# A change to a kernel

A Trainium2 kernel in raw Bass. Each change is traced through the code before it is run; then its result is given, and at the end why.

## The inputs

From the reference program:

~~~python
D_MODEL = 1024
BATCH = 1
SEQ = 512
DEPTH = 2
GRID_W = 64
CTX_LEN = 256
N_MIXERS = 2
HEAD_DIM = 64
N_Q_HEADS = D_MODEL // HEAD_DIM
N_KV_HEADS = N_Q_HEADS // 4
GQA_GROUP = N_Q_HEADS // N_KV_HEADS
Q_DIM = N_Q_HEADS * HEAD_DIM
KV_DIM = N_KV_HEADS * HEAD_DIM
WINDOW = 128
ATTN_BLOCK = 128
ROPE_THETA = 10000.0
ROPE_AXIS_DIM = HEAD_DIM // 2
CONV_WIDTH = 3
D_FF_DENSE = 2816
N_EXPERTS = 8
TOP_K = 2
D_FF_EXPERT = 3584
MOE_BLOCK = 128
LN_EPS = 1e-5
MASK_VALUE = -1e30
DEEPNORM_ALPHA = (2 * DEPTH) ** 0.25
DEEPNORM_BETA = (8 * DEPTH) ** -0.25
N_ATTN_LAYERS = (DEPTH + N_MIXERS - 1) // N_MIXERS
N_CONV_LAYERS = DEPTH // N_MIXERS
N_DENSE_LAYERS = (DEPTH + 1) // 2
N_MOE_LAYERS = DEPTH // 2
kernel_name = 'hybrid_window_gqa_shortconv_moe_dit'
_drawn_inputs = setup_inputs
def setup_inputs(seed: int = 0) -> dict:
    key = jax.random.key(seed)
    ks = jax.random.split(key, 22)
    D = D_MODEL
    def nrm(k, shape, scale):
        return jax.random.normal(k, shape, jnp.float32) * scale
    return {
        'x': nrm(ks[0], (BATCH, SEQ, D), 1.0),
        'c': nrm(ks[1], (BATCH, D), 1.0),
        'ctx': nrm(ks[2], (BATCH, CTX_LEN, D), 1.0),
        'c_ctx': nrm(ks[3], (D,), 1.0),
        'w_mod': nrm(ks[4], (DEPTH, D, 6 * D), 0.5 * D ** -0.5),
        'b_mod': nrm(ks[5], (DEPTH, 6 * D), 0.01),
        'ln_g': 1.0 + nrm(ks[6], (DEPTH, 2, D), 0.02),
        'ln_b': nrm(ks[7], (DEPTH, 2, D), 0.02),
        'attn_w_qkv': nrm(ks[8], (N_ATTN_LAYERS, D, Q_DIM + 2 * KV_DIM), D ** -0.5),
        'attn_w_o': nrm(ks[9], (N_ATTN_LAYERS, Q_DIM, D), Q_DIM ** -0.5 * DEEPNORM_BETA),
        'attn_sink': nrm(ks[10], (N_ATTN_LAYERS, N_Q_HEADS), 0.5),
        'conv_w_in': nrm(ks[11], (N_CONV_LAYERS, D, 3 * D), D ** -0.5),
        'conv_w': nrm(ks[12], (N_CONV_LAYERS, CONV_WIDTH, D), CONV_WIDTH ** -0.5),
        'conv_w_out': nrm(ks[13], (N_CONV_LAYERS, D, D), D ** -0.5 * DEEPNORM_BETA),
        'ffn_w1': nrm(ks[14], (N_DENSE_LAYERS, D, D_FF_DENSE), D ** -0.5),
        'ffn_w3': nrm(ks[15], (N_DENSE_LAYERS, D, D_FF_DENSE), D ** -0.5),
        'ffn_w2': nrm(ks[16], (N_DENSE_LAYERS, D_FF_DENSE, D), D_FF_DENSE ** -0.5 * DEEPNORM_BETA),
        'moe_router': nrm(ks[17], (N_MOE_LAYERS, D, N_EXPERTS), D ** -0.5),
        'moe_w1': nrm(ks[18], (N_MOE_LAYERS, N_EXPERTS, D, D_FF_EXPERT), D ** -0.5),
        'moe_w3': nrm(ks[19], (N_MOE_LAYERS, N_EXPERTS, D, D_FF_EXPERT), D ** -0.5),
        'moe_w2': nrm(ks[20], (N_MOE_LAYERS, N_EXPERTS, D_FF_EXPERT, D), D_FF_EXPERT ** -0.5 * DEEPNORM_BETA),
    }
def setup_inputs(seed=0):
    import zlib
    import numpy as np
    out = dict(_drawn_inputs(seed))
    spreads = {}
    factors = {'ctx': 6.689, 'c_ctx': 3.238, 'b_mod': 6.411, 'attn_sink': 64.0}
    for name, (base, spread) in spreads.items():
        noise = np.random.default_rng([zlib.crc32(name.encode()), seed]).standard_normal(out[name].shape)
        drawn = base * np.exp(spread * noise) if base else spread * noise
        out[name] = __import__('jax').numpy.asarray(drawn.astype(out[name].dtype))
    for name, factor in factors.items():
        out[name] = (out[name] * factor).astype(out[name].dtype)
    return out
~~~

## The kernel

This version passes the check below. Parts that the changes do not touch are left out, as marked.

~~~python
from contextlib import ExitStack, contextmanager
import concourse.bass as bass
from concourse import mybir
F32 = mybir.dt.float32
F32R = mybir.dt.float32r
I32 = mybir.dt.int32
U32 = mybir.dt.uint32
ALU = mybir.AluOpType
ACT = mybir.ActivationFunctionType
AX = mybir.AxisListType
P = 128
D = 1024
KD = D // P
T = 512
CTX = 256
HD = 64
NH = 16
NKV = 4
FF = 2816
NE = 8
FE = 3584
UNIT = 2048
BLK = 128
NBLK = T // BLK
WIN = 3 * BLK
NKEY = CTX + WIN
FF_PARTS = (8, 6, 8)
GROUPS = FE // 512
CAP = 256
MAX_OVER = 2 * T // (CAP + 1)
N_ROWS = (NE + MAX_OVER) * CAP
ALPHA = 4 ** 0.25
EPS = 1e-5
SCALE = HD ** -0.5
MASKED = -1e30
DOWN6 = ([0, 1], [2, 3, 4], [5, 6, 7])
ATT_STEPS = 3 * NH
SEGMENTS = [
# ... lines 39 to 41 left out
N_PRE = sum(n * b for _, n, b in SEGMENTS)
SLOT = {2: (0, 1), 3: (0, 1, 2), 4: (0, 1, 2, 1)}
MOD_A = 8
MOD_E = 12
MOD_B = 4
N_MODB = 7
MOD_AT = {"dn0": 0, "up1": 1, "dn1": 2, "up2": 3, "dn2": 4, "conv": 5, "co": 6}
SM = {}
# ... lines 50 to 54 left out
N_SM = _o
RC = {"ones": (0, 128), "upper": (128, 256), "iota": (256, 264), "base": (264, 272)}
N_RC = 272
class Turns:
    def __init__(self):
        self.at, self.levels = {}, []
    def n(self, key):
        v = self.at.get(key, 0) + 1
        self.at[key] = v
        for i, per in self.levels:
            if per.get(key):
                v = i * per[key] + v
        return v
    def skip(self, key, k):
        self.at[key] = self.at.get(key, 0) + k
    def last(self, key):
        self.skip(key, -1)
        return self.n(key)
    @contextmanager
    def loop(self, eng, count, per, start=0):
        before = dict(self.at)
        with eng.Fori(start, start + count) if isinstance(count, int) else eng.Fori(0, count) as i:
            self.levels.append((i - start if start else i, per))
            yield i
            self.levels.pop()
        for key in set(per) | set(self.at):
            did = self.at.get(key, 0) - before.get(key, 0)
            assert did == per.get(key, 0), (key, did, per.get(key, 0))
            if isinstance(count, int):
                self.at[key] = before.get(key, 0) + count * did
def program(nc, small, xT_in, ctxT_in, rope, maskin, rconst, lnrow, w_mod, w_pre, w_moe, out):
    with ExitStack() as ctx:
        def sem(name):
            return ctx.enter_context(nc.semaphore(name))
        base = 16512
        limit = 229344
        cur = [base]
        def put(name, shape, dt, at=None):
            size = 4
            for s in shape[1:]:
                size *= s
            off = cur[0] if at is None else at
            t = nc.alloc_sbuf_tensor_at(name, shape, dt, offset=off)
            if at is None:
                cur[0] += size
                assert cur[0] <= limit, (name, cur[0])
            else:
                assert at + size <= limit, (name, at + size)
            return t
        RAW = [put(f"raw{i}", [P, UNIT], F32) for i in range(4)]
        o_hi = cur[0]
        HI = [put(f"hi{i}", [P, UNIT], F32R) for i in range(3)]
        o_lo = cur[0]
        LO = [put(f"lo{i}", [P, UNIT], F32R) for i in range(3)]
        o_xz = cur[0]
        XZ = put("xz", [P, KD, T], F32)
        o_ah = cur[0]
        AH = put("ah", [P, KD, T], F32R)
        o_al = cur[0]
        AL = put("al", [P, KD, T], F32R)
        SMALL = put("small", [P, N_SM], F32)
        MOD = put("mod", [P, 2, 2 * 48], F32)
        COEF = put("coef", [P, 4, 4, KD], F32)
        CG = put("cg", [P, KD], F32)
        SILC = put("silc", [P, KD, 2], F32)
        IDR = put("idr", [P, P], F32R)
        NRM = put("nrm", [P, NH], F32)
        NM = put("nm", [P, NH], F32)
        LSUM = put("lsum", [P, NH], F32)
        ES = put("es", [P, NH], F32)
        RS = put("rs", [P, NH], F32)
        NSINK = put("nsink", [P, NH], F32)
        CWG = put("cwg", [P, 3, 2], F32)
        cur[0] = (cur[0] + 31) // 32 * 32
        r2 = cur[0]
        Q = put("q", [P, KD, T], F32, r2)
        CX = put("cx", [P, KD, CTX], F32, r2)
        K = put("k", [P, 2, T + 2 * BLK], F32, r2 + 16384)
        VH = put("vh", [P, NBLK + 2, 256], F32R, r2 + 22528)
        VL = put("vl", [P, NBLK + 2, 256], F32R, r2 + 28672)
        KCH = put("kch", [P, 2, CTX], F32R, r2 + 34816)
        KCL = put("kcl", [P, 2, CTX], F32R, r2 + 36864)
        VCH = put("vch", [P, 2, 256], F32R, r2 + 38912)
        VCL = put("vcl", [P, 2, 256], F32R, r2 + 40960)
        MASK = put("mask", [P, NBLK, 2 * BLK], F32R, r2 + 43008)
        o = r2 + 47104
        CXH = put("cxh", [P, KD, CTX], F32R, o)
        CXL = put("cxl", [P, KD, CTX], F32R, o + 8192)
        COS = put("cos", [P, T], F32, o + 16384)
        SIN = put("sin", [P, T], F32, o + 18432)
        ROT = put("rot", [P, T], F32, o + 20480)
        MASKF = put("maskf", [P, NBLK, 2 * BLK], F32, o)
        QSH = put("qsh", [P, KD, BLK], F32R, o)
        QSL = put("qsl", [P, KD, BLK], F32R, o + 4096)
        KSH = put("ksh", [P, 2, WIN], F32R, o + 8192)
        KSL = put("ksl", [P, 2, WIN], F32R, o + 11264)
        VSH = put("vsh", [P, 3, 256], F32R, o + 14336)
        VSL = put("vsl", [P, 3, 256], F32R, o + 17408)
        PR = [put(f"pr{i}", [P, NKEY], F32, o + 20480 + 2560 * i) for i in range(3)]
        PTH = [put(f"pth{i}", [P, 5, 2, BLK], F32R, o_hi + 8192 + 5120 * i) for i in range(2)]
        PTL = [put(f"ptl{i}", [P, 5, 2, BLK], F32R, at) for i, at in enumerate((o_hi + 8192 + 10240, o_lo + 8192))]
        FH = put("fh", [P, KD, T], F32R, r2)
        FL = put("fl", [P, KD, T], F32R, r2 + 16384)
        SG = [put(f"sg{i}", [P, T], F32, r2 + 32768 + 2048 * i) for i in range(2)]
        CS = put("cs", [P, 2, T], F32, r2 + 32768)
        UP = put("up", [P, 2, T + 2], F32, r2 + 36864)
        YC = put("yc", [P, 2, T], F32, r2 + 40992)
        o = limit // 32 * 32 - 18432
        ZS = put("zs", [P, T], F32, o)
        QS = put("qs", [P, T], F32, o + 2048)
        M2 = put("m2", [P, T], F32, o + 4096)
        VAR = put("var", [P, T], F32, o + 6144)
        RSTD = put("rstd", [P, T], F32, o + 8192)
        SQ = [put(f"sq{i}", [P, T], F32, o + 10240 + 2048 * i) for i in range(2)]
        TMP = [put(f"tmp{i}", [P, T], F32, o + 14336 + 2048 * i) for i in range(2)]
        TM2 = put("tm2", [P, 2, T], F32, o + 14336)
        assert r2 + 47104 + 28672 <= limit and r2 + 45152 <= o
        HF = put("hf", [P, KD, T], F32, o_ah)
        HT = put("ht", [P, 4, D], F32, o_al)
        XTH = put("xth", [P, KD, CAP], F32R, o_xz)
        XTL = put("xtl", [P, KD, CAP], F32R, o_xz + 8192)
        XR = put("xr", [P, 4, D], F32, r2)
        RAW += [put(f"raw{i}", [P, UNIT], F32, r2 + 16384 + 8192 * (i - 4)) for i in (4, 5)]
        XG = put("xg", [P, 2, D], F32, r2 + 32768)
        HH = put("hh", [P, 2, 2, CAP], F32R, r2 + 40960)
        HL = put("hl", [P, 2, 2, CAP], F32R, r2 + 45056)
        SE = put("se", [P, 2, 2 * CAP], F32, r2 + 49152)
        HE = put("he", [P, 2, 2 * CAP], F32, r2 + 53248)
        RT = put("rt", [P, N_RC], F32, r2 + 45088)
        ZT = put("zt", [P, D], F32, r2 + 46176)
        MP = [put(f"mp{i}", [P, 512], F32, o_lo + 16384 + 2048 * i) for i in range(4)]
        MP += [put(f"mp{i}", [P, 512], F32, o_hi + 18432 + 2048 * (i - 4)) for i in (4, 5)]
        SILP = put("silp", [P, KD, 32], F32, o_hi + 16384)
        SEL = put("sel", [P, 2], F32, o_hi + 17408)
        MT = put("mt", [P, 4, 256], F32, r2 + 46176)
        MSB = put("msb", [P, 2 * MOD_B, 256], F32, r2 + 50272)
        o = r2 + 65536
        LG = put("lg", [P, 4, NE], F32, o + 1088)
        MX = put("mx", [P, 4, 8], F32, o + 1216)
        IX = put("ix", [P, 4, 8], U32, o + 1344)
        IXF = put("ixf", [P, 4, 2], F32, o + 1472)
        OH = put("oh", [P, 2, 4, NE], F32, o + 1504)
        MM = put("mm", [P, 4, NE], F32, o + 1760)
        DD = put("dd", [P, 4, 4], F32, o + 1888)
        PB = put("pb", [P, 4, NE], F32, o + 1952)
        PT1 = put("pt1", [P, 4, NE], F32, o + 2080)
        DF = put("df", [P, 2, 4], F32, o + 2208)
        RF = put("rf", [P, 16], F32, o + 2240)
        OV = put("ov", [P, 3, NE], F32, o + 2304)
        ADJ = put("adj", [P, NE], F32, o + 2400)
        YS = put("ys", [P, 2, D], F32, o_al)
        o = r2 + 68000 // 32 * 32
        DI = put("di", [P, 2, 4], U32, o)
        GA = put("ga", [P, 2, 4], F32, o + 32)
        RI = put("ri", [P, 16], I32, o + 64)
        assert o + 128 <= limit
        LNR = put("lnr", [P, 2, D], F32, base)
        G2R = put("g2r", [P, D], F32, base + 8192)
        DG = put("dg", [P, KD, P], F32, base + 12288)
        YG = [[put(f"yg{i}{c}", [P, D], F32, base + 16384 + 8192 * i + 4096 * c) for c in range(2)] for i in range(2)]
        ZF = [put(f"zf{i}", [P, D], F32, base + 32768 + 4096 * i) for i in range(4)]
        BST = put("bst", [P, 2, 6], F32, base + 49152)
        BAG = put("bag", [P, 4], F32, base + 49280)
        PS = ctx.enter_context(nc.psum_tensor("ps", [P, 8, 512], F32))
        xg_d = nc.dram_tensor("dispatched_x", [N_ROWS, D], F32).ap()
        yg_d = nc.dram_tensor("expert_y", [N_ROWS, D], F32).ap()
        small_in, xin, cxin, rope_in, mask_in, rc_in, lnr_in = map(sem, (
            "small_in", "x_in", "ctx_in", "rope_in", "mask_in", "routing_const_in", "lnrow_in"))
# ... lines 223 to 227 left out
        modw_in, pool_step, mod_sums = sem("w_mod_in"), sem("pool_step"), sem("mod_sums")
        mod_full, mrow_ready = sem("mod_full"), sem("mrow_ready")
        mod_free = sem("mod_free")
        silp_zero, sel_ready, alpha_done = sem("silp_zero"), sem("sel_ready"), sem("alpha_done")
        dve_step = sem("dve_step")
        silc_ready, idr_ready, pads_ready = map(sem, ("silc_ready", "idr_ready", "pads_ready"))
        xz_ready, hf_ready = sem("xz_ready"), sem("hf_ready")
        tmp_ready, ah_ready, al_ready = map(sem, ("tmp_ready", "ah_ready", "al_ready"))
        ctx_tmp, cxh_ready, cxl_ready = map(sem, ("ctx_tmp", "cxh_ready", "cxl_ready"))
# ... lines 237 to 262 left out
        def sm(name):
            a, b = SM[name]
            return SMALL[:, a:b]
# ... lines 266 to 274 left out
        def scores_view(b):
            return PS[:, 2 * b:2 * b + 2, :].rearrange("p b n -> p (b n)")[:, 512 - CTX:512 + WIN]
        def raw8(s):
            return RAW[s][:].rearrange("p (k n) -> p k n", k=KD)
        def modcol(layer, chunk):
            a = layer * 48 + chunk * 8
            return MOD[:, 0, a:a + 8]
        def ring_per(units):
            per = {}
            for r in SLOT[units]:
                for key in ("raw", "hs", "ud"):
                    per[(key, r)] = per.get((key, r), 0) + 1
            return per
        MOE_BODY = [(p, p % 3) for p in range(6)]
        PER_EXP_RING = {}
# ... lines 290 to 293 left out
        def times(per, n):
            return {k: v * n for k, v in per.items()}
        def plus_ahead(per):
            per = dict(per)
            for r, h in MOE_BODY[:2]:
                for key in (("raw", r), ("hs", h), ("ud", h)):
                    if key in per:
                        per[key] += 1
            return per
        def pt_view():
            return PS[:, 4:6, :].rearrange("p b n -> p (b n)")[:, 0:NKEY].rearrange("p (c n) -> p c n", n=BLK)
        def out_view(g, f):
            return PS[HD * f:HD * f + HD, 6 + g % 2, :].rearrange("p (j f n) -> p j f n", j=2, f=2)[:, :, f, :]
# ... lines 307 to 346 left out
                def link(ins):
                    ins.then_inc(dve_step, 1)
                    dve.wait_ge(dve_step, t.n("step"))
# ... lines 350 to 377 left out
        def attention_pe(pe, three):
            pe.wait_ge(idr_ready, 2)
            with pe.Fori(0, NBLK) as b:
                pe.wait_ge(kvl_ready, b + 1)
                for h in range(NH + 4):
                    if h < NH:
# ... lines 384 to 392 left out
                        pe.matmul(edge, IDR[:], MASK[:, bass.ds(b, 1), :].rearrange("p o (c n) -> p (o c) n", c=2),
                                  start=False, stop=True, skip_group_check=True).then_inc(s_full[f], 1)
                    if 2 <= h < NH + 2:
                        o = h - 2
# ... lines 397 to 420 left out
        def _(sp):
            t = Turns()
            sp.dma_start(SMALL[:], small).then_inc(small_in, 16)
            def load(slot, src):
                sp.wait_ge(raw_used[slot], t.n(("raw", slot)))
                sp.dma_start(RAW[slot][:], src).then_inc(raw_loaded[slot], 16)
            for u in range(MOD_A):
                load(u % 4, w_mod[u])
            sp.dma_start(MASKF[:], maskin).then_inc(mask_in, 16)
            sp.dma_start(CX[:], ctxT_in).then_inc(cxin, 16)
            load(0, w_pre[0])
            sp.dma_start(XZ[:], xT_in).then_inc(xin, 16)
            load(1, w_pre[1])
            sp.dma_start(COS[:], rope[:, 0:T]).then_inc(rope_in, 16)
            sp.dma_start(SIN[:], rope[:, T:2 * T]).then_inc(rope_in, 16)
            for e in range(MOD_E // 2):
                load(2, w_mod[MOD_A + 2 * e])
# ... lines 438 to 453 left out
            def unit(i):
                return w_moe[bass.ds(i, 1), :, :].rearrange("o p n -> (o p) n") if not isinstance(i, int) else w_moe[i]
            def group(first):
                for j in range(2, 8):
                    load(j % 6, unit(first + j))
            for j in range(4):
                load(j, unit(j))
            sp.wait_ge(routed, 1)
            sp.wait_ge(scattered, 16 * 8)
            for j in range(4, 8):
                load(j % 6, unit(j))
# ... lines 465 to 470 left out
            with sp.If(n_over > 0):
# ... lines 472 to 474 left out
                with t.loop(sp, n_over, per_x) as x:
# ... lines 476 to 478 left out
                    with t.loop(sp, GROUPS, per_g) as g:
                        group(e * (6 * GROUPS) + g * 6)
            sp.wait_ge(y_done, 1)
            sp.dma_start(LNR[:], lnrow.rearrange("p (a n) -> p a n", a=2)).then_inc(lnr_in, 16)
            outv = out[0].rearrange("(t p) d -> t p d", p=P)
            for i in range(4):
                sp.wait_ge(out_ready, i + 1) if i < 3 else sp.wait_ge(out_last, 1)
                sp.dma_start(outv[i], ZF[i][:]).then_inc(out_done, 16)
            sp.wait_ge(out_done, 64)
        @block.gpsimd
        def _(pool):
            pool.wait_ge(ol_ready, 4 * NBLK)
            pool.dma_start(RT[:], rconst).then_inc(rc_in, 16)
            pool.wait_ge(zero_ready, 1)
# ... lines 493 to 500 left out
            def fetch(u):
                pool.dma_start(RAW[3][:], w_mod[MOD_A + MOD_E + u]).then_inc(modw_in, 16)
# ... lines 503 to 530 left out
            def rows(buf, i):
                at = slice(i * CAP, (i + 1) * CAP) if isinstance(i, int) else bass.ds(i * CAP, CAP)
                return buf[at, :].rearrange("(s p) n -> p s n", p=P)
            def store(i, n):
                pool.wait_ge(ys_a, n + 1)
                pool.wait_ge(ys_b, n + 1)
                pool.sem_inc(pool_turn, 1)
                pool.dma_start(rows(yg_d, i), YS[:]).then_inc(y_out, 16)
                pool.wait_ge(y_out, n * 16)
                pool.sem_inc(ys_free, 1)
# ... lines 541 to 568 left out
        def _(act):
            t = Turns()
            def full_split(r, h):
                act.wait_ge(raw_loaded[r], t.n(("raw", r)) * 16)
                act.wait_ge(unit_done[h], t.n(("hs", h)))
                act.activation(HI[h][:], RAW[r][:], ACT.Copy).then_inc(hi_ready[h], 1)
            def done(h):
                act.wait_ge(unit_done[h], t.n(("ud", h)) + 1)
# ... lines 577 to 586 left out
            act.activation(SILC[:].rearrange("p k v -> p (k v)"), sm("cc"), ACT.Silu)
            act.wait_ge(silp_zero, 1)
            act.activation(SILP[:, :, 0:2], sm("cc").rearrange("p (k v) -> p k v", v=2), ACT.Silu).then_inc(silc_ready, 1)
            act.activation(IDR[:], ident, ACT.Copy).then_inc(idr_ready, 1)
            for p in range(MOD_A // 2):
                act.wait_ge(raw_used[2 * (p % 2) + 1], 2 + p // 2)
                act.activation(MP[p][:], PS[:, p, :], ACT.Copy).then_inc(mrow_ready, 1)
            def mod_part(e):
                act.wait_ge(raw_used[3], 4 + e)
                act.wait_ge(mod_full, 1)
                act.activation(MP[e][:], PS[:, 6, :], ACT.Copy).then_inc(mrow_ready, 1)
            act.wait_ge(mask_in, 16)
            act.activation(MASK[:], MASKF[:], ACT.Copy).then_inc(idr_ready, 1)
            cnt = {"tmp": 0}
            def to_hi(k):
                cnt["tmp"] += 1
                act.wait_ge(tmp_ready, cnt["tmp"])
                act.activation(AH[:, k, :], TMP[k % 2][:], ACT.Copy).then_inc(ah_ready, 1)
            def scale_x(stage, k):
                act.activation(XZ[:, k, :], XZ[:, k, :], ACT.Identity, bias=COEF[:, stage, 3, k:k + 1],
                               scale=COEF[:, stage, 2, k:k + 1]).then_inc(xz_ready, 1)
            act.wait_ge(idr_ready, 2)
            for k in range(KD):
                act.wait_ge(ctx_tmp, k + 1)
                act.activation(CXH[:, k, :], TMP[k % 2][:, 0:CTX], ACT.Copy).then_inc(cxh_ready, 1)
            for r in range(4):
                t.skip(("raw", r), 2)
            full_split(0, 0)
            for k in range(KD):
                to_hi(k)
            for k in range(KD):
                act.activation(XZ[:, k, :], XZ[:, k, :], ACT.Copy, scale=ALPHA).then_inc(alpha_done, 1)
            for r in (2, 3):
                t.skip(("raw", r), MOD_E // 2)
            def layer_norm(stage):
                act.wait_ge(stats_full, stage)
                act.activation(M2[:], PS[:, 6, :], ACT.Square).then_inc(m2_ready, 1)
                act.wait_ge(var_ready, stage)
                act.activation(RSTD[:], VAR[:], ACT.Sqrt).then_inc(sd_ready, 1)
            zc = [0]
            def square(k):
                zc[0] += 1
                act.wait_ge(z_ready, zc[0])
                act.activation(SQ[k % 2][:], XZ[:, k, :], ACT.Square).then_inc(sq_ready, 1)
            fl = {"n": 0}
            for name, count, units in SEGMENTS:
                svs = SLOT[units]
                ns = units
                if name[:2] == "up":
                    f0 = fl["n"]
                    act.preload_act_table(ACT.Silu)
                    with t.loop(act, count, ring_per(units)) as i:
                        for j, h in enumerate(svs):
# ... lines 640 to 645 left out
                            act.activation(FH[:, bass.ds(i * ns + j, 1), :].rearrange("p o n -> p (o n)"),
                                           TMP[b][:], ACT.Copy).then_inc(fh_ready, 1)
                    fl["n"] += count * ns
                    continue
                if name == "conv":
                    with t.loop(act, count, ring_per(units)) as i:
                        for j, h in enumerate(svs):
# ... lines 653 to 655 left out
                            if j == 0:
                                act.activation(CS[:], PS[:, 0:2, :], ACT.Copy).then_inc(cs_ready, 1)
                            elif j == 2:
                                act.wait_ge(yc_ready, i + 1)
                                act.activation(FH[:, bass.ds(i * 2, 2), :], TM2[:], ACT.Copy).then_inc(fh_ready, 1)
                    continue
                if name == "q":
# ... lines 663 to 670 left out
                for j, h in enumerate(svs):
# ... lines 672 to 675 left out
                    if name == "kv" and j == 0:
                        act.activation(KCH[:].rearrange("p a n -> p (a n)"), PS[:, 2, :], ACT.Copy).then_inc(kvh_ready, 1)
                        mod_part(0)
                    if name == "kv" and j == 1:
# ... lines 680 to 714 left out
            def expert_round(r):
# ... lines 716 to 734 left out
                act.wait_ge(ys_free, r)
                act.activation(YS[:, 0, :].rearrange("p (b n) -> p b n", b=2), PS[:, 4:6, :], ACT.Copy).then_inc(ys_a, 1)
            def ahead():
                for r, h in MOE_BODY[:2]:
                    full_split(r, h)
            def unused():
                for _, h in MOE_BODY[:2]:
                    t.skip(("ud", h), 1)
# ... lines 743 to 753 left out
            act.wait_ge(g2_full, 1)
            act.activation(G2R[:].rearrange("p (b n) -> p b n", b=2), PS[:, 0:2, :], ACT.Copy).then_inc(g2_ready, 1)
            for i in range(4):
                act.wait_ge(yg_in[i % 2], 32 * (i // 2 + 1))
                act.activation(ZF[i][:], YG[i % 2][0][:], ACT.Copy, scale=GA[:, 0, i:i + 1]).then_inc(z_part, 1)
                act.wait_ge(v_ready, i + 1)
                act.activation(BAG[:, 3:4], BAG[:, 2:3], ACT.Sqrt).then_inc(sdf_ready, 1)
        @block.vector
        def _(dve):
            t = Turns()
            def step(ins):
                ins.then_inc(dve_step, 1)
                dve.wait_ge(dve_step, t.n("step"))
            def split(r, h):
                dve.wait_ge(hi_ready[h], t.n(("hs", h)))
                dve.tensor_tensor(LO[h][:], RAW[r][:], HI[h][:].bitcast(F32), ALU.subtract).then_inc(raw_used[r], 1)
            def done(h):
                dve.wait_ge(unit_done[h], t.n(("ud", h)) + 1)
            mf = [1]
            def mod_batch(n):
                first = MOD_A + MOD_E + n * MOD_B
                cols_ = slice(2 * first, 2 * (first + MOD_B))
                dve.wait_ge(mod_full, t.n("mod"))
                dve.scalar_tensor_tensor(out=MOD[:, 0, cols_], in0=PS[:, 7, 0:2 * MOD_B], scalar=float(D),
                                         in1=bmod[:, 0, cols_], op0=ALU.mult, op1=ALU.add).then_inc(mod_free, 1)
                mf[0] += 1
            dve.memset(SILP[:], 0.0).then_inc(silp_zero, 1)
            dve.memset(K[:, :, 0:BLK], 0.0)
            dve.memset(K[:, :, BLK + T:], 0.0)
# ... lines 783 to 789 left out
            step(dve.tensor_tensor(SEL[:], ident[:, 0:2], ident[:, 32:34], ALU.add))
            step(dve.tensor_tensor(SEL[:], SEL[:], ident[:, 64:66], ALU.add))
            dve.tensor_tensor(SEL[:], SEL[:], ident[:, 96:98], ALU.add).then_inc(sel_ready, 1)
            dve.wait_ge(mod_full, t.n("mod"))
            dve.tensor_tensor(MOD[:, :, 0:2 * MOD_A], PS[:, 7, 0:4 * MOD_A].rearrange("p (t v) -> p v t", v=2),
                              bmod[:, :, 0:2 * MOD_A], ALU.add).then_inc(mod_free, 1)
            mf[0] += 1
            dve.wait_ge(mod_free, mf[0])
            dve.tensor_scalar(COEF[:, 0, 0, :], modcol(0, 1), 1.0, None, ALU.add)
            step(dve.tensor_scalar(CG[:], MOD[:, 1, 8:16], 1.0, None, ALU.add))
            dve.wait_ge(cxin, 16)
            for k in range(KD):
                if k >= 2:
                    dve.wait_ge(cxl_ready, k - 1)
                dve.tensor_scalar(TMP[k % 2][:, 0:CTX], CX[:, k, :], CG[:, k:k + 1], MOD[:, 1, k:k + 1],
                                  ALU.mult, ALU.add).then_inc(ctx_tmp, 1)
                dve.wait_ge(ctx_tmp, k + 1)
                dve.wait_ge(cxh_ready, k + 1)
                dve.tensor_tensor(CXL[:, k, :], TMP[k % 2][:, 0:CTX], CXH[:, k, :].bitcast(F32),
                                  ALU.subtract).then_inc(cxl_ready, 1)
            nt = [0]
            def modulate(stage, shift, n_of):
                for k in range(KD):
                    n_of(k)
                    nt[0] += 1
                    if nl[0]:
                        dve.wait_ge(al_ready, nl[0])
                    dve.tensor_scalar(TMP[k % 2][:], XZ[:, k, :], COEF[:, stage, 0, k:k + 1], shift[:, k:k + 1],
                                      ALU.mult, ALU.add).then_inc(tmp_ready, 1)
                    if k >= 1:
                        low(k - 1)
                low(KD - 1)
            nl = [0]
            def low(k):
                nl[0] += 1
                dve.wait_ge(tmp_ready, nl[0])
                dve.wait_ge(ah_ready, nl[0])
                dve.tensor_tensor(AL[:, k, :], TMP[k % 2][:], AH[:, k, :].bitcast(F32),
                                  ALU.subtract).then_inc(al_ready, 1)
            split(0, 0)
            dve.wait_ge(xin, 16)
            dve.wait_ge(cxl_ready, KD)
            modulate(0, MOD[:, 0, 0:8], lambda k: None)
            dve.wait_ge(al_ready, KD)
            def coefs(stage, ln, layer, ch_shift, ch_scale):
                c = COEF[:, stage]
                dve.wait_ge(mod_free, mf[0])
                g, b = lng[:, ln, :], lnb[:, ln, :]
                step(dve.tensor_scalar(c[:, 2, :], modcol(layer, ch_scale), 1.0, None, ALU.add))
                dve.tensor_tensor(c[:, 0, :], c[:, 2, :], g, ALU.mult)
                step(dve.tensor_tensor(c[:, 3, :], c[:, 2, :], b, ALU.mult))
                step(dve.tensor_tensor(c[:, 1, :], c[:, 3, :], modcol(layer, ch_shift), ALU.add))
                dve.tensor_scalar(c[:, 2, :], g, ALPHA, None, ALU.mult)
                step(dve.tensor_scalar(c[:, 3, :], b, ALPHA, None, ALU.mult))
            def norm_start(stage):
                dve.wait_ge(m2_ready, stage)
                dve.scalar_tensor_tensor(out=VAR[:], in0=PS[:, 7, :], scalar=EPS, in1=M2[:], op0=ALU.add,
                                         op1=ALU.subtract).then_inc(var_ready, 1)
                for k in range(4):
                    dve.tensor_tensor(XZ[:, k, :], XZ[:, k, :], PS[:, 6, :], ALU.subtract)
                dve.wait_ge(sd_ready, stage)
                step(dve.reciprocal(RSTD[:], RSTD[:]))
                for k in range(4, KD):
                    ins = dve.tensor_tensor(XZ[:, k, :], XZ[:, k, :], PS[:, 6, :], ALU.subtract)
                step(ins)
            def norm_k(k):
                step(dve.tensor_tensor(XZ[:, k, :], XZ[:, k, :], RSTD[:], ALU.mult))
            nz = [0]
            ns_ = [0]
            def residual(k, src, gate):
                return dve.scalar_tensor_tensor(out=XZ[:, k, :], in0=src, scalar=gate[:, k:k + 1], in1=XZ[:, k, :],
                                                op0=ALU.mult, op1=ALU.add)
# ... lines 862 to 1112 left out
            def unused():
                for _, h in MOE_BODY[:2]:
                    t.skip(("ud", h), 1)
# ... lines 1116 to 1135 left out
            def fstep(ins):
                fn[0] += 1
                ins.then_inc(fs, 1)
                dve.wait_ge(fs, fn[0])
            for i in range(4):
# ... lines 1141 to 1156 left out
                fstep(dve.reciprocal(BAG[:, 3:4], BAG[:, 3:4]))
                dve.tensor_scalar(z[:], z[:], BAG[:, 0:1], BAG[:, 3:4], ALU.subtract, ALU.mult).then_inc(n_ready, 1)
                if i == 3:
                    dve.wait_ge(n_ready, 4)
# ... lines 1161 to 1165 left out
        def _(pe):
            t = Turns()
            def three(outp, wh, wl, ah, al, first, last):
                pe.matmul(outp, wh, ah, start=first, stop=False, skip_group_check=True)
                pe.matmul(outp, wh, al, start=False, stop=False, skip_group_check=True)
                return pe.matmul(outp, wl, ah, start=False, stop=last, skip_group_check=True)
            def ready(r, h):
                pe.wait_ge(hi_ready[h], t.n(("hs", h)))
                pe.wait_ge(raw_used[r], t.n(("raw", r)) + 1)
            def pair(p):
                pe.wait_ge(pair_free[p], t.n(("pair", p)))
            def unit_k(h, outs, ah=AH, al=AL, arrived=None):
                hi = HI[h][:].rearrange("p (k n) -> p k n", k=KD)
                lo = LO[h][:].rearrange("p (k n) -> p k n", k=KD)
                for c, k in walk(arrived):
                    if c == 0:
                        here(arrived, k)
                    ins = three(outs[c], hi[:, k, c * P:(c + 1) * P], lo[:, k, c * P:(c + 1) * P],
                                ah[:, k, :], al[:, k, :], k == 0, k == KD - 1)
                ins.then_inc(unit_done[h], 1)
            def walk(arrived):
                if arrived is None:
                    return [(c, k) for c in range(2) for k in range(KD)]
                return [(c, k) for k in range(KD) for c in range(2)]
            def here(arrived, k):
                if arrived is not None:
                    pe.wait_ge(al_ready, arrived + k + 1)
            pe.wait_ge(silc_ready, 1)
            def mod_unit(r, outs):
                pe.wait_ge(raw_loaded[r], t.n(("raw", r)) * 16)
                for k in range(KD):
                    j = 32 * (k % 4)
                    ins = pe.matmul(outs[j:j + 32, :], SILP[:, k, :], raw8(r)[:, k, :], start=(k < 4), stop=(k >= 4),
                                    skip_group_check=True, tile_position=(0, j))
                ins.then_inc(raw_used[r], 1)
            for u in range(MOD_A):
                mod_unit(u % 4, PS[:, u // 2, (u % 2) * 256:(u % 2 + 1) * 256])
            pe.wait_ge(sel_ready, 1)
            pe.wait_ge(mod_free, t.n("mod"))
            for p in range(MOD_A // 2):
                pe.wait_ge(mrow_ready, p + 1)
                for c in range(4):
                    at = 2 * (4 * p + c)
                    ins = pe.matmul(PS[:, 7, at:at + 2], MP[p][:, c * P:(c + 1) * P], SEL[:], start=True, stop=True,
                                    skip_group_check=True)
            ins.then_inc(mod_full, 1)
            def mod_pair(e):
                if e:
                    pe.wait_ge(mrow_ready, MOD_A // 2 + e)
                for j in range(2):
                    mod_unit(2 + j, PS[:, 6, j * 256:(j + 1) * 256])
            def mod_cols(e):
                if e == 0:
                    pe.wait_ge(mod_free, t.n("mod"))
                pe.wait_ge(mrow_ready, MOD_A // 2 + e + 1)
                for c in range(4):
                    at = 4 * e + c
                    ins = pe.matmul(PS[:, 7, at:at + 1], MP[e][:, c * P:(c + 1) * P], SEL[:, 0:1], start=True, stop=True,
                                    skip_group_check=True)
                if e == MOD_E // 2 - 1:
                    ins.then_inc(mod_full, 1)
            pe.wait_ge(cxl_ready, KD)
            def stats(stage):
                pe.wait_ge(stats_in, stage)
                pe.wait_ge(mod_free, t.n("mod"))
                pe.matmul(PS[:, 6, :], mean_w, ZS[:], start=True, stop=True)
                pe.matmul(PS[:, 7, :], mean_w, QS[:], start=True, stop=True).then_inc(stats_full, 1)
            fl_n = 0
            def mod_batch(n):
                pe.wait_ge(mod_sums, (n + 1) * MOD_B)
                pe.wait_ge(mod_free, t.n("mod"))
                for c in range(2 * MOD_B):
                    at = (n % 2) * MOD_B + c // 2
                    ins = pe.matmul(PS[:, 7, c:c + 1], MSB[:, at, (c % 2) * P:(c % 2 + 1) * P], mean_w[:, 0:1],
                                    start=True, stop=True, skip_group_check=True)
                ins.then_inc(mod_full, 1)
            for name, count, units in SEGMENTS:
# ... lines 1243 to 1247 left out
                if name == "kv":
                    for r, h, j in pos:
# ... lines 1250 to 1252 left out
                        if j == 0:
                            pair(0)
                            pair(1)
                            for c in range(2):
                                for k in range(KD):
                                    three(PS[:, 2, c * CTX:(c + 1) * CTX], hi[:, k, c * P:(c + 1) * P],
                                          lo[:, k, c * P:(c + 1) * P], CXH[:, k, :], CXL[:, k, :], k == 0, k == KD - 1)
                            unit_k(h, [PS[:, 0, :], PS[:, 1, :]], arrived=0)
                            mod_pair(0)
                        else:
# ... lines 1263 to 1341 left out
            def rows(i):
                if i >= 2:
                    pe.wait_ge(tr_free, i - 1)
                else:
                    pair(1 + i)
                src = HF if i < 4 else XZ
                for k in range(KD):
                    ins = pe.transpose(PS[:, 2 + 2 * (i % 2) + k // 4, (k % 4) * P:(k % 4 + 1) * P],
                                       src[:, k, (i % 4) * P:(i % 4 + 1) * P], ident)
                ins.then_inc(tr_full, 1)
# ... lines 1352 to 1370 left out
            def turn_hidden(q, tiles):
                pe.wait_ge(he_ready, t.n("he"))
                for k in range(2):
                    for s in range(tiles):
                        ins = pe.transpose(PS[:, 2 * q, k * CAP + s * P:k * CAP + (s + 1) * P],
                                           HE[:, q, s * 256 + k * P:s * 256 + (k + 1) * P], ident)
                ins.then_inc(ht_full, 1)
# ... lines 1378 to 1427 left out
            def unused():
                for r, h in MOE_BODY[:2]:
                    ready(r, h)
                    pe.sem_inc(unit_done[h], 1)
# ... lines 1432 to 1446 left out
def kernel(**inputs):
# ... lines 1448 to 1452 left out
    def cols(w):
        return w.reshape(KD, P, -1, 256).transpose(2, 1, 0, 3).reshape(-1, P, UNIT)
# ... lines 1455 to 1458 left out
    split = {
        "kv": cols(wqkv[:, D:]), "q": cols(wqkv[:, :D][:, feat]), "o": cols(a["attn_w_o"][0][feat]),
        "co": cols(a["conv_w_out"][0]),
        "conv": cols(a["conv_w_in"][0]).reshape(3, 4, P, UNIT)[[1, 2, 0]].transpose(1, 0, 2, 3).reshape(12, P, UNIT),
    }
# ... lines 1464 to 1490 left out
    def put(name, v):
        lo, hi = SM[name]
        small[:, lo:hi] = v.reshape(P, hi - lo)
# ... lines 1494 to 1508 left out
    rope = np.concatenate([np.tile(np.cos(ang), (2, 1)), np.tile(np.sin(ang) * sign, (2, 1))], axis=1).astype(f)
# ... lines 1510 to 1528 left out
    args = [nc.dram_tensor(k, v.shape, F32, kind="ExternalInput").ap() for k, v in arrays.items()]
    args.append(nc.dram_tensor("out", (1, T, D), F32, kind="ExternalOutput").ap())
# ... lines 1531 to 1534 left out
~~~

## The check

Each version is built for the chip and then run in the instruction-level simulator with its race detector on. The run must end, and the outputs must be finite and agree with the reference within bounds. A version can fail by a data race, a semaphore race, a deadlock, NaN or inf, wrong values, a read of memory that it has not written, or a refusal by the build. The simulator fills memory that was never written with NaN and refuses most reads of bytes that still belong to an earlier tile. The race detector takes semaphore waits and drains, with what follows from them, as order. Queue order serves between TensorE's matmuls and transposes, except in the row-tile case below; on another engine it does not order a compute instruction's write after an earlier compute instruction's read, whatever the distance. It also counts as data races, when nothing orders them, two engines on one PSUM bank and 32-partition quadrant, reads included; two matmuls from different row tiles of one tiling mode into one bank and quadrant; and two Pool instructions in which different Q7 cores both read or both write the same 16 partitions, the cores being counted from each operand's start partition. A wait on an engine's compute instruction covers its earlier compute instructions. Most reads of SBUF or PSUM bytes last written under another tensor's name are refused, padding included.

## Change 1, to the kernel above

~~~diff
--- before.py
+++ after.py
@@ -143,7 +143,7 @@
         COS = put("cos", [P, T], F32, o + 16384)
         SIN = put("sin", [P, T], F32, o + 18432)
         ROT = put("rot", [P, T], F32, o + 20480)
-        MASKF = put("maskf", [P, NBLK, 2 * BLK], F32, o)
+        MASKF = put("maskf", [P, NBLK, 2 * BLK], F32, r2 + 8192)
         QSH = put("qsh", [P, KD, BLK], F32R, o)
         QSL = put("qsl", [P, KD, BLK], F32R, o + 4096)
         KSH = put("ksh", [P, 2, WIN], F32R, o + 8192)
@@ -228,7 +228,7 @@
         modw_in, pool_step, mod_sums = sem("w_mod_in"), sem("pool_step"), sem("mod_sums")
         mod_full, mrow_ready = sem("mod_full"), sem("mrow_ready")
         mod_free = sem("mod_free")
-        silp_zero, sel_ready, alpha_done = sem("silp_zero"), sem("sel_ready"), sem("alpha_done")
+        silp_zero, sel_ready, alpha_done, cg_ready = map(sem, ("silp_zero", "sel_ready", "alpha_done", "cg_ready"))
         dve_step = sem("dve_step")
         silc_ready, idr_ready, pads_ready = map(sem, ("silc_ready", "idr_ready", "pads_ready"))
         xz_ready, hf_ready = sem("xz_ready"), sem("hf_ready")
@@ -424,12 +424,14 @@
             def load(slot, src):
                 sp.wait_ge(raw_used[slot], t.n(("raw", slot)))
                 sp.dma_start(RAW[slot][:], src).then_inc(raw_loaded[slot], 16)
-            for u in range(MOD_A):
+            for u in range(6):
                 load(u % 4, w_mod[u])
-            sp.dma_start(MASKF[:], maskin).then_inc(mask_in, 16)
             sp.dma_start(CX[:], ctxT_in).then_inc(cxin, 16)
             load(0, w_pre[0])
+            for u in (6, 7):
+                load(u % 4, w_mod[u])
             sp.dma_start(XZ[:], xT_in).then_inc(xin, 16)
+            sp.dma_start(MASKF[:], maskin).then_inc(mask_in, 16)
             load(1, w_pre[1])
             sp.dma_start(COS[:], rope[:, 0:T]).then_inc(rope_in, 16)
             sp.dma_start(SIN[:], rope[:, T:2 * T]).then_inc(rope_in, 16)
@@ -588,15 +590,19 @@
             act.wait_ge(silp_zero, 1)
             act.activation(SILP[:, :, 0:2], sm("cc").rearrange("p (k v) -> p k v", v=2), ACT.Silu).then_inc(silc_ready, 1)
             act.activation(IDR[:], ident, ACT.Copy).then_inc(idr_ready, 1)
-            for p in range(MOD_A // 2):
+            def mod_row(p):
                 act.wait_ge(raw_used[2 * (p % 2) + 1], 2 + p // 2)
                 act.activation(MP[p][:], PS[:, p, :], ACT.Copy).then_inc(mrow_ready, 1)
+            for p in range(3):
+                mod_row(p)
+            for r in range(4):
+                t.skip(("raw", r), 2)
+            full_split(0, 0)
+            mod_row(3)
             def mod_part(e):
                 act.wait_ge(raw_used[3], 4 + e)
                 act.wait_ge(mod_full, 1)
                 act.activation(MP[e][:], PS[:, 6, :], ACT.Copy).then_inc(mrow_ready, 1)
-            act.wait_ge(mask_in, 16)
-            act.activation(MASK[:], MASKF[:], ACT.Copy).then_inc(idr_ready, 1)
             cnt = {"tmp": 0}
             def to_hi(k):
                 cnt["tmp"] += 1
@@ -605,19 +611,23 @@
             def scale_x(stage, k):
                 act.activation(XZ[:, k, :], XZ[:, k, :], ACT.Identity, bias=COEF[:, stage, 3, k:k + 1],
                                scale=COEF[:, stage, 2, k:k + 1]).then_inc(xz_ready, 1)
-            act.wait_ge(idr_ready, 2)
+            act.wait_ge(cxin, 16)
+            act.wait_ge(cg_ready, 1)
             for k in range(KD):
-                act.wait_ge(ctx_tmp, k + 1)
-                act.activation(CXH[:, k, :], TMP[k % 2][:, 0:CTX], ACT.Copy).then_inc(cxh_ready, 1)
-            for r in range(4):
-                t.skip(("raw", r), 2)
-            full_split(0, 0)
+                act.activation(CXH[:, k, :], CX[:, k, :], ACT.Identity, bias=MOD[:, 1, k:k + 1],
+                               scale=CG[:, k:k + 1]).then_inc(cxh_ready, 1)
+            act.wait_ge(xin, 16)
             for k in range(KD):
-                to_hi(k)
+                act.activation(AH[:, k, :], XZ[:, k, :], ACT.Identity, bias=MOD[:, 0, k:k + 1],
+                               scale=COEF[:, 0, 0, k:k + 1]).then_inc(ah_ready, 1)
+            cnt["tmp"] += KD
+            act.wait_ge(tmp_ready, KD)
             for k in range(KD):
                 act.activation(XZ[:, k, :], XZ[:, k, :], ACT.Copy, scale=ALPHA).then_inc(alpha_done, 1)
             for r in (2, 3):
                 t.skip(("raw", r), MOD_E // 2)
+            act.wait_ge(mask_in, 16)
+            act.activation(MASK[:], MASKF[:], ACT.Copy).then_inc(idr_ready, 1)
             def layer_norm(stage):
                 act.wait_ge(stats_full, stage)
                 act.activation(M2[:], PS[:, 6, :], ACT.Square).then_inc(m2_ready, 1)
@@ -790,23 +800,27 @@
             step(dve.tensor_tensor(SEL[:], ident[:, 0:2], ident[:, 32:34], ALU.add))
             step(dve.tensor_tensor(SEL[:], SEL[:], ident[:, 64:66], ALU.add))
             dve.tensor_tensor(SEL[:], SEL[:], ident[:, 96:98], ALU.add).then_inc(sel_ready, 1)
+            split(0, 0)
             dve.wait_ge(mod_full, t.n("mod"))
             dve.tensor_tensor(MOD[:, :, 0:2 * MOD_A], PS[:, 7, 0:4 * MOD_A].rearrange("p (t v) -> p v t", v=2),
                               bmod[:, :, 0:2 * MOD_A], ALU.add).then_inc(mod_free, 1)
             mf[0] += 1
             dve.wait_ge(mod_free, mf[0])
             dve.tensor_scalar(COEF[:, 0, 0, :], modcol(0, 1), 1.0, None, ALU.add)
-            step(dve.tensor_scalar(CG[:], MOD[:, 1, 8:16], 1.0, None, ALU.add))
+            dve.tensor_scalar(CG[:], MOD[:, 1, 8:16], 1.0, None, ALU.add).then_inc(cg_ready, 1)
+            dve.wait_ge(cg_ready, 1)
             dve.wait_ge(cxin, 16)
-            for k in range(KD):
-                if k >= 2:
-                    dve.wait_ge(cxl_ready, k - 1)
-                dve.tensor_scalar(TMP[k % 2][:, 0:CTX], CX[:, k, :], CG[:, k:k + 1], MOD[:, 1, k:k + 1],
-                                  ALU.mult, ALU.add).then_inc(ctx_tmp, 1)
-                dve.wait_ge(ctx_tmp, k + 1)
-                dve.wait_ge(cxh_ready, k + 1)
-                dve.tensor_tensor(CXL[:, k, :], TMP[k % 2][:, 0:CTX], CXH[:, k, :].bitcast(F32),
-                                  ALU.subtract).then_inc(cxl_ready, 1)
+            for k in range(KD + 1):
+                if k < KD:
+                    if k >= 2:
+                        dve.wait_ge(cxl_ready, k - 1)
+                    dve.tensor_scalar(TMP[k % 2][:, 0:CTX], CX[:, k, :], CG[:, k:k + 1], MOD[:, 1, k:k + 1],
+                                      ALU.mult, ALU.add).then_inc(ctx_tmp, 1)
+                if k >= 1:
+                    dve.wait_ge(ctx_tmp, k)
+                    dve.wait_ge(cxh_ready, k)
+                    dve.tensor_tensor(CXL[:, k - 1, :], TMP[(k - 1) % 2][:, 0:CTX], CXH[:, k - 1, :].bitcast(F32),
+                                      ALU.subtract).then_inc(cxl_ready, 1)
             nt = [0]
             def modulate(stage, shift, n_of):
                 for k in range(KD):
@@ -826,7 +840,6 @@
                 dve.wait_ge(ah_ready, nl[0])
                 dve.tensor_tensor(AL[:, k, :], TMP[k % 2][:], AH[:, k, :].bitcast(F32),
                                   ALU.subtract).then_inc(al_ready, 1)
-            split(0, 0)
             dve.wait_ge(xin, 16)
             dve.wait_ge(cxl_ready, KD)
             modulate(0, MOD[:, 0, 0:8], lambda k: None)
@@ -1198,17 +1211,22 @@
                     ins = pe.matmul(outs[j:j + 32, :], SILP[:, k, :], raw8(r)[:, k, :], start=(k < 4), stop=(k >= 4),
                                     skip_group_check=True, tile_position=(0, j))
                 ins.then_inc(raw_used[r], 1)
-            for u in range(MOD_A):
-                mod_unit(u % 4, PS[:, u // 2, (u % 2) * 256:(u % 2 + 1) * 256])
             pe.wait_ge(sel_ready, 1)
             pe.wait_ge(mod_free, t.n("mod"))
-            for p in range(MOD_A // 2):
-                pe.wait_ge(mrow_ready, p + 1)
-                for c in range(4):
-                    at = 2 * (4 * p + c)
-                    ins = pe.matmul(PS[:, 7, at:at + 2], MP[p][:, c * P:(c + 1) * P], SEL[:], start=True, stop=True,
-                                    skip_group_check=True)
+            for p in range(MOD_A // 2 + 1):
+                if p < MOD_A // 2:
+                    if p == MOD_A // 2 - 1:
+                        t.skip(("raw", 0), 1)
+                    for j in range(2):
+                        mod_unit((2 * p + j) % 4, PS[:, p, j * 256:(j + 1) * 256])
+                if p >= 1:
+                    pe.wait_ge(mrow_ready, p)
+                    for c in range(4):
+                        at = 2 * (4 * (p - 1) + c)
+                        ins = pe.matmul(PS[:, 7, at:at + 2], MP[p - 1][:, c * P:(c + 1) * P], SEL[:], start=True,
+                                        stop=True, skip_group_check=True)
             ins.then_inc(mod_full, 1)
+            t.skip(("raw", 0), -1)
             def mod_pair(e):
                 if e:
                     pe.wait_ge(mrow_ready, MOD_A // 2 + e)
@@ -1224,7 +1242,6 @@
                                     skip_group_check=True)
                 if e == MOD_E // 2 - 1:
                     ins.then_inc(mod_full, 1)
-            pe.wait_ge(cxl_ready, KD)
             def stats(stage):
                 pe.wait_ge(stats_in, stage)
                 pe.wait_ge(mod_free, t.n("mod"))
@@ -1253,10 +1270,12 @@
                         if j == 0:
                             pair(0)
                             pair(1)
-                            for c in range(2):
-                                for k in range(KD):
+                            for k in range(KD):
+                                pe.wait_ge(cxl_ready, k + 1)
+                                for c in range(2):
                                     three(PS[:, 2, c * CTX:(c + 1) * CTX], hi[:, k, c * P:(c + 1) * P],
-                                          lo[:, k, c * P:(c + 1) * P], CXH[:, k, :], CXL[:, k, :], k == 0, k == KD - 1)
+                                          lo[:, k, c * P:(c + 1) * P], CXH[:, k, :], CXL[:, k, :],
+                                          (c, k) == (0, 0), k == KD - 1)
                             unit_k(h, [PS[:, 0, :], PS[:, 1, :]], arrived=0)
                             mod_pair(0)
                         else:
~~~

### Trace

1. Hunks in order.
 - `MASKF` moves from `o` to `r2 + 8192`, inside `Q`.
 - Semaphore `cg_ready` is added.
 - SP: `w_pre[0]` loads into slot 0 before `w_mod[6]` and `w_mod[7]`; the `MASKF` load goes after `XZ`.
 - ACT: `mod_row(3)` comes after `full_split(0, 0)`; the MASK copy moves to the end. `CXH` is made from `CX`, and `AH` from `XZ`, by Identity affines. The `to_hi` loop becomes `cnt["tmp"] += KD` plus `wait_ge(tmp_ready, KD)`.
 - DVE: `split(0, 0)` is earlier, CG increments `cg_ready`, and the context loop is skewed by one.
 - PE: the mod units are interleaved with the SEL matmuls, the blanket `cxl_ready` wait goes, and the context matmuls run k-outer with one start on bank 2.

2. MASKF bytes. `CX` takes 8*256*4 = 8192 bytes, r2 to r2+8192. `MASKF` takes 4*256*4 = 4096, r2+8192 to r2+12288. `K` starts at r2+16384. Among the tensors in play at that time only `Q` shares the bytes. Is the mask read before Q is written? The ACT copy `MASK[:], MASKF[:]` waits `mask_in` and precedes every later `full_split`, so a q unit's matmul, and any Q write that follows it, comes after a `hi_ready` increment queued behind the copy. The same chain covers ACT's new reads of `CX`. `CXH` at `o` no longer shares bytes with the mask, so the removed `act.wait_ge(idr_ready, 2)` has nothing left to guard there.

3. SP and the raw slots. `raw_used` starts at 1 by the passing counts (`2 + p // 2`, and `t.n + 1` in `ready`). Loads 0..5 use slots 0,1,2,3,0,1. `w_pre[0]` is slot 0's third and waits `raw_used[0] >= 3`, which is 1 + u0 + u4. u6 waits slot 2 >= 2, and u7 waits slot 3 >= 2. PE at p=2 runs u4 and u5, which need only loads already issued. At p=3 it waits `raw_loaded[2] >= 32`. No cycle so far.

4. ACT against PE. mod_row(0) needs slot 1 >= 2, row 1 slot 3 >= 2, row 2 slot 1 >= 3 (u5). Then `full_split(0, 0)` waits `raw_loaded[0] >= 48` after a skip of 2. mod_row(3) needs slot 3 >= 3 (u7). PE's trips: p=1 waits mrow 1, p=2 waits 2, p=3 waits 3 after units 6 and 7, p=4 waits 4. All of these are reachable. DVE's split needs `hi_ready[0] >= 1` and then adds the fourth count to `raw_used[0]`; PE's `ready` wants 3+1 = 4. The `t.skip(("raw", 0), 1)` is undone by -1, and slot 0 is not used in between, so it changes nothing.

5. PSUM in that phase. ACT reads bank p only after both units of p. PE then writes bank p+1 or bank 7. The SEL matmuls are single complete products with start=True. Bank 7 is read by DVE only after `mod_full`. `HI[0]` and `LO[0]` end 8192 bytes into their regions, clear of SILP/MP at +16384. No conflict.

6. CG and COEF. DVE writes COEF, then CG with `.then_inc(cg_ready, 1)`. ACT's wait on that covers both, and the MOD write ordered by the `mod_free` wait. `cxin` and `xin` are waited by ACT before its first `CX` and `XZ` reads. The affines take [P,1] scale and bias operands, which ScalarE allows.

7. Skewed DVE context loop. k=0 writes TMP[0]. k=1 writes TMP[1], then CXL(0). k=2 waits `cxl_ready >= 1`, which CXL(0) gave, before rewriting TMP[0]. k=7 waits 6, and CXL(5) was issued on trip 6. k=8 does only CXL(7). `cxl_ready >= KD` then guards `modulate`. This closes.

8. Bank 2 accumulation. The first matmul, (c,k) = (0,0), has start and clears the whole bank's bits on all four quadrants. The c=1 half at k=0 runs without start over clear bits and overwrites; later passes add. The PSUM page of the Trainium skill describes exactly this idiom for disjoint columns. Each k waits `cxl_ready >= k+1`, and CXL(k) followed CXH(k).

9. Does ACT's in-place alpha scaling of `XZ` follow every read of `XZ`? There are now two sets of readers. DVE's are `tensor_scalar(TMP[k % 2], XZ[:, k, :], ...)`, each incrementing `tmp_ready`; the wait for 8 covers all of them. ACT's own are the new `act.activation(AH[:, k, :], XZ[:, k, :], ...)`, incrementing `ah_ready`. ACT never waits on `ah_ready`. The only wait between is `act.wait_ge(tmp_ready, KD)`.

10. What does that wait imply about ACT's own reads? In `modulate`, trip k=0 writes tmp 1. Trip 1 writes tmp 2, then low(0) waits ah 1. Trip 4 waits al 3, writes tmp 5, then low(3) waits ah 4. At trip 7, nl is 6: DVE waits `al_ready >= 6`, then issues the write that makes tmp_ready 8. The last `ah_ready` wait before it is low(5)'s, for 6. low(6) and low(7), which wait for 7 and 8, come after the eighth tmp increment. So `tmp_ready >= 8` proves AH(0)..AH(5) complete and says nothing of AH(6) and AH(7).

11. Can another chain close it? After AH(6) and AH(7), ACT executes only the tmp wait and then eight writes `XZ[:, k, :] <- XZ[:, k, :] * ALPHA`. These increment `alpha_done`, which ACT does not wait on between them. No drain is printed. The write of XZ[:, 6, :] therefore follows the AH(6) read by ACT queue order alone, and likewise for k=7. Under the check, queue order outside TensorE does not order a write after an earlier read, at any distance. In the old code ACT's only reads of XZ here were the scaling instructions' own, `to_hi` read TMP, and tmp 8 covered DVE. The old `idr_ready` wait before CXH was a guard for this same kind of hazard.

12. Remaining: `cnt["tmp"]` is 8, so later `to_hi` starts at 9, matching nt. The lost `step` was counted by `t.n`, so dve_step stays consistent. A single against a double rounding in AH versus TMP is absorbed by AL = TMP - AH. Values look right.

13. Weighing: deadlock, PSUM and values close. The one open place is ACT's write of XZ slices 6 and 7 after its own unwaited reads. It is absent from the wait graph on every schedule and comes early in the run. Forecast: a data race on `XZ`.

Verdict before the run: it fails with a data race (chance of passing: 8 in 100).

### Result

The version passed the check. It also gave the right result on a Trainium2 chip.

## Why change 1 passed

A near version failed with a data race:

~~~text
RaceCondition: Single-core race (core 0)
WRITE(tmp0_118) without proper synchronization with prior op WRITE(maskf_90) that updates mask_in to 16, but this WRITE only waited on mask_in >= 0. The prior op is SDMA packets on HWDGE queue of SP (qSPDynamicHW) engines 0,1,2,3,4,5,6,7,8,9,10,11,12,13,14,15 (#12 on engine 0).
Prior Instruction I-199 :  SP DMACopy out=[dt.float32@maskf_90_set:[[1024, 128], [1, 1024]]] in=[dt.float32@mask_set:[[1024, 128], [1, 1024]]] queue=qSPDynamicHW mode=Copy oob_is_err=True cce_op=AluOpType.bypass single_packet=False ant_dge_precooked=True  update:S[mask_in]+=16
[cut]
~~~

From that version to this one:

~~~diff
--- before.py
+++ after.py
@@ -144,5 +144,5 @@
         SIN = put("sin", [P, T], F32, o + 18432)
         ROT = put("rot", [P, T], F32, o + 20480)
-        MASKF = put("maskf", [P, NBLK, 2 * BLK], F32, o + 22528)
+        MASKF = put("maskf", [P, NBLK, 2 * BLK], F32, r2 + 8192)
         QSH = put("qsh", [P, KD, BLK], F32R, o)
         QSL = put("qsl", [P, KD, BLK], F32R, o + 4096)
~~~

The mask buffer is the place that could most easily have broken. `MASKF` holds 4096 bytes. At `r2 + 8192` it starts where `CX` ends and stops below `K` at `r2 + 16384`, so of the buffers of this phase only `Q` shares its bytes. ACT's copy `act.activation(MASK[:], MASKF[:], ACT.Copy)` waits for `mask_in` and stands before ACT's later splits, so a q unit's products come after it.

In the near version `MASKF` lay at `o + 22528`, r2+69632 to r2+73728. `TMP[0]` lies at 225248 to 227296, and the message shows that the two overlap. The message names the write to `tmp0_118` against I-199, the mask DMA, with no wait on `mask_in`. That write is likely DVE's first `tensor_scalar` into `TMP[0]`. The rule, from the check and the message, is that a DMA's write must be ordered by a wait, such as one on its semaphore, or by what follows from waits and drains, before another writes those bytes. The passing kernel before the change kept `MASKF` at `o`, clear of `TMP`.

Bank 2 stays right through `(c, k) == (0, 0)`, as step 8 found. The `XZ` pair of steps 9 to 11 has no printed wait, yet no race was reported and the chip result was right. Nothing printed explains why.

The trace in hindsight. Step 11 went wrong, and step 13 made its finding certain "on every schedule". The count in step 10 holds: the eighth `tmp_ready` follows a wait for only six `ah_ready`, so no printed wait covers the reads behind AH(6) and AH(7) before `XZ[:, k, :]` is scaled in place. Step 11 took the sentence on queue order as enough to predict a report for this pair. The run reports none. By the check's stated rule the forecast could be argued; the printed code alone does not show what clears the pair, so the reason stays open. On the chip, the Trainium skill's TensorE page calls ScalarE's queue strict FIFO, which fits the right result without proving order of each access.

Step 2 reached the right result on the mask, but named only `Q` and never set the buffer against `TMP`, where the near version failed. The other closings, steps 3 to 8, agree with the pass.

To carry over. When a scratch buffer with its own DMA moves or loads later, add up its byte range against every overlay live before its semaphore is waited for, including those placed down from `limit`, such as `TMP`.
